# A change to a kernel

A Trainium2 kernel in raw Bass. Each change is traced through the code before it is run; then its result is given, and at the end why.

## The inputs

From the reference program:

~~~python
D_MODEL = 2048
BATCH = 1
SEQ = 256
DEPTH = 2
CHUNK = 64
N_EVEN = (DEPTH + 1) // 2
N_ODD = DEPTH // 2
POOL_WIDTH = D_MODEL // 2
POOL_WINDOWS = (2, 4, 8, 16)
POOL_GROUP = POOL_WIDTH // len(POOL_WINDOWS)
GLA_HEADS = 4
GLA_DV = (D_MODEL // 2) // GLA_HEADS
GLA_DK = GLA_DV // 2
GLA_GATE_RANK = 16
GLA_TAU = 16.0
OFF_Q = POOL_WIDTH
OFF_K = OFF_Q + GLA_HEADS * GLA_DK
OFF_V = OFF_K + GLA_HEADS * GLA_DK
OFF_R = OFF_V + GLA_HEADS * GLA_DV
OFF_LR = OFF_R + GLA_HEADS * GLA_DV
P_AB = OFF_LR + GLA_GATE_RANK
MIX_AB = POOL_WIDTH + GLA_HEADS * GLA_DV
ATT_HEADS = 16
ATT_HEAD_DIM = D_MODEL // ATT_HEADS
ATT_PAST_CHUNKS = 8
REL_CLIP = 256
FFN_DIM = 5504
CONV_WIDTH = 3
ALPHA = (2.0 * DEPTH) ** 0.25
BETA = (8.0 * DEPTH) ** -0.25
LN_EPS = 1e-5
kernel_name = "hybrid_pool_gla_chunkattn_deepnorm_adaln"
_drawn_inputs = setup_inputs
def setup_inputs(seed: int = 0) -> dict:
    key = jax.random.key(seed)
    ks = jax.random.split(key, 20)
    D = D_MODEL
    def nrm(k, shape, scale):
        return jax.random.normal(k, shape, jnp.float32) * scale
    return {
        "x": nrm(ks[0], (BATCH, SEQ, D), 1.0),
        "c": nrm(ks[1], (BATCH, D), 1.0),
        "w_ada": nrm(ks[2], (DEPTH, D, 6 * D), 0.2 * D ** -0.5),
        "b_ada": nrm(ks[3], (DEPTH, 6 * D), 0.01),
        "ln_g": 1.0 + nrm(ks[4], (DEPTH, 2, D), 0.02),
        "ln_b": nrm(ks[5], (DEPTH, 2, D), 0.02),
        "w_in_ab": nrm(ks[6], (N_EVEN, D, P_AB), D ** -0.5),
        "w_gate_lr": nrm(ks[7], (N_EVEN, GLA_GATE_RANK, GLA_HEADS * GLA_DK), GLA_GATE_RANK ** -0.5),
        "b_gate": nrm(ks[8], (N_EVEN, GLA_HEADS * GLA_DK), 0.1),
        "gla_norm_g": 1.0 + nrm(ks[9], (N_EVEN, GLA_HEADS * GLA_DV), 0.02),
        "w_pool": nrm(ks[10], (N_EVEN, len(POOL_WINDOWS), POOL_GROUP, POOL_GROUP), POOL_GROUP ** -0.5),
        "pool_scale": 1.0 + nrm(ks[11], (N_EVEN, POOL_WIDTH), 0.02),
        "w_out_ab": nrm(ks[12], (N_EVEN, MIX_AB, D), BETA * MIX_AB ** -0.5),
        "w_qkv": nrm(ks[13], (N_ODD, D, 3 * D), D ** -0.5),
        "rel_bias": nrm(ks[14], (N_ODD, ATT_HEADS, 2 * REL_CLIP + 1), 0.5),
        "w_o": nrm(ks[15], (N_ODD, D, D), BETA * D ** -0.5),
        "w_up": nrm(ks[16], (DEPTH, D, 2 * FFN_DIM), D ** -0.5),
        "conv_w": nrm(ks[17], (DEPTH, CONV_WIDTH, FFN_DIM), CONV_WIDTH ** -0.5),
        "conv_b": nrm(ks[18], (DEPTH, FFN_DIM), 0.02),
        "w_down": nrm(ks[19], (DEPTH, FFN_DIM, D), BETA * FFN_DIM ** -0.5),
    }
def setup_inputs(seed=0):
    import zlib
    import numpy as np
    out = dict(_drawn_inputs(seed))
    spreads = {}
    factors = {'b_ada': 5.477,
     'w_gate_lr': 3.425,
     'b_gate': 8.0,
     'gla_norm_g': 8.0,
     'pool_scale': 8.0,
     'conv_b': 8.0}
    for name, (base, spread) in spreads.items():
        noise = np.random.default_rng([zlib.crc32(name.encode()), seed]).standard_normal(out[name].shape)
        drawn = base * np.exp(spread * noise) if base else spread * noise
        out[name] = __import__('jax').numpy.asarray(drawn.astype(out[name].dtype))
    for name, factor in factors.items():
        out[name] = (out[name] * factor).astype(out[name].dtype)
    return out
~~~

## The kernel

This version passes the check below. Parts that the changes do not touch are left out, as marked.

~~~python
import concourse.bass as bass
from concourse import mybir
from contextlib import ExitStack
D = 2048
S = 256
P = 128
F = 5504
KT = D // P
NT = S // P
NCOL = 512
UNIT = 2048
CH = 64
POOL_W = D // 2
WINDOWS = (2, 4, 8, 16)
PG = POOL_W // len(WINDOWS)
GH, GDV, GDK, GRANK, GTAU = 4, 256, 128, 16, 16.0
OFF_Q = POOL_W
OFF_K = OFF_Q + GH * GDK
OFF_V = OFF_K + GH * GDK
OFF_R = OFF_V + GH * GDV
OFF_LR = OFF_R + GH * GDV
AH, AD = 16, 128
REL = 256
DEPTH = 2
ALPHA = (2.0 * DEPTH) ** 0.25
EPS = 1e-5
FT = F // P
# ... lines 28 to 31 left out
ADA_HALVES = KT // 2
CONST_COLS = 7 * P
BAND = 3 * P
def plan():
    four = (4, 4, 4, 4)
# ... lines 37 to 43 stand in the diff
        phases += [(layer, "up_a", FT_A // 2, four, 4),
                   (layer, "down_a", 4, (4, 4, 4, 4, 2, 2), 0 if last else 2),
                   (layer, "up_b", FT_B // 2 + 1, four, 0 if last else 5),
                   (layer, "down_b", 4, (4, 4, 4, 4, 4, 3), 0 if last else 2)]
    out, unit, chunk, block = {}, 0, 0, 8
    for layer, name, chunks, kts, blocks in phases:
# ... lines 50 to 55 left out
def build(nc, A, out):
# ... lines 57 to 60 left out
    PH = plan()
    ctx = ExitStack()
    with ctx:
# ... lines 64 to 74 left out
        ada_acc = place("ada_acc", [P, NCOL], region(NCOL * 4))
        gate = place("gate", [P, D], region(D * 4))
        r_u = region(2 * KT * S * 4)
        uhi = place("u_hi", [P, KT, S], r_u, f32r)
        ulo = place("u_lo", [P, KT, S], r_u + KT * S * 4, f32r)
# ... lines 80 to 86 left out
        mod = place("mod", [P, DEPTH * 96], region(DEPTH * 96 * 4))
# ... lines 88 to 113 left out
        w_lrh = place("w_lr_hi", [P, KT, GRANK], r_w + 40960 + 1024, f32r)
        w_lrl = place("w_lr_lo", [P, KT, GRANK], r_w + 40960 + 2048, f32r)
        lr = place("lr", [P, NT, GRANK], r_u + KT * S * 4 + 8 * S * 4 + 4096)
        lrT = place("lr_T", [GRANK, S], r_u + KT * S * 4 + 8 * S * 4 + 4096 + 128)
        w_g = place("w_gate", [GRANK, GH * GDK], r_s + 8192)
        acc_start = place("ada_acc_start", [P, NCOL], r_w + 40960)
# ... lines 120 to 126 stand in the diff
        prob = place("prob", [P, 2, 3 * P], r_s + 4096)
        probT = place("prob_T", [P, 2, 3 * P], r_s + 7168)
        def cst(i):
# ... lines 130 to 138 left out
        gbn = small[:, 64:112].rearrange("p (h s) -> p h s", h=8)
# ... lines 140 to 145 left out
        bank = [ctx.enter_context(nc.psum_tensor(f"bank{i}", [P, NCOL], f32)) for i in range(8)]
        T = bank[4:6]
        ada_p = bank[6]
        sems = {}
        def sem(name):
            if name not in sems:
                sems[name] = ctx.enter_context(nc.semaphore(name))
            return sems[name]
# ... lines 154 to 157 left out
        w_used = sem("w_used")
        acc_free = sem("acc_free")
# ... lines 160 to 162 left out
        a_out = sem("ada_out")
# ... lines 164 to 166 left out
        u32_done = sem("u32_done")
        u_hi_done = sem("u_hi_done")
        u_ready = sem("u_ready")
        U_FIRST, U_MIX, U_LN, U_ATT = 0, 8, {0: 16, 1: 24, 2: 48}, 32
        T_X, T_MIX, T_LN = 0, 8, {0: 16, 1: 24, 2: 32}
# ... lines 172 to 180 left out
        y_sum = sem("y_sum")
        y_done = sem("y_done")
        H0 = {"up_a": 0, "up_b": FT_A // 2}
# ... lines 184 to 196 stand in the diff
        block = ctx.enter_context(nc.Block())
        def pairs(e, lo, hi, body):
            n = (hi - lo) // 2
            assert 2 * n == hi - lo
# ... lines 201 to 203 left out
            elif n:
                with e.Fori(0, n) as i:
                    body(lo, i)
                    body(lo + 1, i)
        def ada_of(key, lo, c0, i):
            src = ADA.get((*key, lo))
            if src is None:
# ... lines 211 to 217 stand in the diff
        def unit_no(ph, c0, i, j):
            u = ph["unit"] + c0 * ph["n"] + j
            return u, u + 2 * ph["n"] * i
        def ada_rows(e, ns, acc, m, lo, hi):
            for r in range(lo, hi):
                half = r // 2
                if r % 2 == 0:
                    e.wait_ge(a_loaded[half % ADA_SLOTS], 32 * m + 16 * (half // ADA_SLOTS + 1))
                w = ada_w[:, half % ADA_SLOTS, r % 2, :]
                if r == 0:
                    ns.tensor_scalar(acc[:, :], w, silu_c[:, 0:1], None, ALU.mult).then_inc(a_step, 1)
                else:
                    e.wait_ge(a_step, m * KT + (A0 + r))
                    ns.scalar_tensor_tensor(acc[:, :], w, silu_c[:, r:r + 1], acc[:, :],
                                            ALU.mult, ALU.add).then_inc(a_step, 1)
        @block.sync
        def _(sp):
            def load_unit(ph, c0, i, j, halves):
                u, un = unit_no(ph, c0, i, j)
                sp.wait_ge(w_lo, un + 1)
                for dst, src in halves(raw[:, u % RAW_SLOTS, :]):
                    sp.dma_start(dst, src).then_inc(w_loaded[u % RAW_SLOTS], 16)
            def load_half(blk, half):
                layer, part, n, m = blk
                sp.wait_ge(a_step, m * KT + 2 * half + 2)
                w = A["w_ada"][layer].rearrange("(k p) (s n c) -> p k s n c", p=P, s=6, n=4)
                sp.dma_start(ada_w[:, half % ADA_SLOTS], w[:, 2 * half:2 * half + 2, part, n, :]
                             ).then_inc(a_loaded[half % ADA_SLOTS], 16)
            def phase(key, lo, hi, mix=False):
# ... lines 247 to 261 left out
                def body(c0, i):
                    beside, c = ada_of(key, lo, c0, i), 2 * i + c0
                    for j in range(ph["n"]):
                        k = ph["kts"][j]
                        if name in ("up_a", "up_b"):
                            load_unit(ph, c0, i, j, lambda r: [
                                (r.rearrange("p (k s f) -> p k s f", k=k, s=2)[:, :, s, :],
                                 w[:, 4 * j:4 * j + 4, s, c, :]) for s in range(2)])
                        else:
                            k0, cut = base + first[j], (k + 1) // 2
                            load_unit(ph, c0, i, j, lambda r: [
                                (r[:, a * NCOL:b * NCOL].rearrange("p (k n) -> p k n", n=NCOL),
                                 w[:, k0 + a:k0 + b, c, :]) for a, b in ((0, cut), (cut, k))])
                        if mix and j == 1 and c0 == lo and i == 0:
                            for blk in [GLA_FIRST] * (layer == 0) + [
                                    (*b, MIX_FIRST[layer] + n) for n, b in enumerate(MIX[layer])]:
                                for half in range(ADA_HALVES):
                                    load_half(blk, half)
                        if beside and j:
                            blk, row, n_rows = beside
                            so_far = after[ph["n"], n_rows // 2]
                            for half in range(so_far[j - 1], so_far[j]):
                                load_half(blk, row // 2 + half)
# ... lines 285 to 291 left out
            def gate_load(layer, part, uses):
                if uses:
                    sp.wait_ge(y_done, uses)
                sp.dma_start(gate[:, :], A["b_ada"][layer:layer + 1, part * D:(part + 1) * D].broadcast_to((P, D))
                             ).then_inc(sem("gate_in"), 16)
            def ln_load(s):
                layer, which = divmod(s, 2)
                if s:
                    sp.wait_ge(sem("ln_done"), s)
# ... lines 301 to 320 left out
            sp.dma_start(consts[:, :], A["consts"]).then_inc(sem("const_in"), 16)
            for half in range(ADA_HALVES):
                load_half((0, 0, 0, 0), half)
            row_list = [A["b_ada"][l] for l in range(DEPTH)]
            for l in range(DEPTH):
                row_list += [A["conv_w"][l, i] for i in range(3)] + [A["conv_b"][l]]
            row_list += [A["pool_scale"][0], A["gla_norm_g"][0]]
            for i, src in enumerate(row_list):
# ... lines 329 to 344 stand in the diff
            sp.dma_start(b_g[:, :], A["b_gate"][0:1, :].broadcast_to((P, GH * GDK))).then_inc(sem("gla_in"), 16)
            sp.dma_start(band[:, :, :], A["band"]).then_inc(sem("pool_in"), 16)
            for g in range(4):
                sp.dma_start(w_pool[:, g], A["w_pool"][0, g].rearrange("(k p) n -> p k n", p=P)
# ... lines 349 to 355 left out
            sp.wait_ge(sem("ln_done"), 2)
# ... lines 357 to 363 left out
            sp.wait_ge(sem("att_s"), AH)
# ... lines 365 to 368 left out
            for n in range(4):
                sp.wait_ge(sem("ln_chunk"), 13 + n)
                sp.dma_start(out_v[:, :, n * NCOL:(n + 1) * NCOL], x[:, :, n * NCOL:(n + 1) * NCOL]
                             ).then_inc(sem("out_done"), 16)
            sp.wait_ge(sem("out_done"), 4 * 16)
        @block.scalar
        def _(act):
            def hi_unit(ph, c0, i, j, width):
                u, un = unit_no(ph, c0, i, j)
                act.wait_ge(w_loaded[u % RAW_SLOTS], 32 * (u // RAW_SLOTS + 1) + 16 * ph["n"] * i)
                if u >= HL_SLOTS:
                    act.wait_ge(wh_used, un - 1)
                    act.wait_ge(w_lo, un + (RAW_SLOTS - 1))
                nc.scalar.activation(whi[:, u % HL_SLOTS, 0:width], raw[:, u % RAW_SLOTS, 0:width], ACT.Copy
                                     ).then_inc(w_hi, 1)
            def steps(key, lo, hi, mid=None, tail=None, more=True):
                ph = PH[key]
                def body(c0, i):
                    own = 2 if key[1] == "up_b" and c0 == 11 else ph["n"]
                    for j in range(2, own + 2):
                        if j >= own and not more and c0 == hi - 1:
                            continue
                        width = ph["kts"][j] * NCOL if j < own else UNIT
                        hi_unit(ph, c0, i, j, width)
                        if j == 2 and mid:
                            mid(c0, i)
                    if tail:
                        tail(c0, i)
                if hi - lo == 1 or not more:
                    for c in range(lo, hi):
                        body(c, 0)
                else:
                    pairs(act, lo, hi, body)
            def chunk_end(key, c0, i):
                ph = PH[key]
                own = 2 if key[1] == "up_b" and c0 == 11 else ph["n"]
                act.wait_ge(w_used, unit_no(ph, c0, i, own)[1])
            def copy_out(dst, key):
                def tail(c0, i):
                    chunk_end(key, c0, i)
                    for t in range(NT):
                        ins = nc.scalar.activation(dst(t, c0, i), bank[2 * (c0 % 2) + t][:, :], ACT.Copy)
                    ins.then_inc(acc_free, 1)
                return tail
            def piece(g, t, src, kt, scale=None, bias=None, src_sbuf=False):
                act.wait_ge(u_ready, g + 1)
                slot = t % 2 if isinstance(t, int) else 0
                for k in range(2):
                    ins = nc.scalar.activation(u32[:, slot, k * S:(k + 1) * S], src(k), ACT.Identity,
                                               scale=scale(k), bias=bias(k) if bias else 0.0)
                ins.then_inc(u32_done, 1)
                act.wait_ge(u32_done, g + 1)
                if not src_sbuf:
                    pass
                nc.scalar.activation(uhi[:, kt:kt + 2, :], u32[:, slot, :].rearrange("p (k s) -> p k s", k=2),
                                     ACT.Copy).then_inc(u_hi_done, 1)
            act.wait_ge(sem("c_T"), 1)
            nc.scalar.activation(silu_c[:, :], bank[2][:, 0:KT], ACT.Silu).then_inc(sem("silu_c"), 1)
            for v in range(8):
                act.wait_ge(t_full, T_X + v + 1)
# ... lines 429 to 453 stand in the diff
            act.wait_ge(acc_free, 2 + 8)
            for t in range(NT):
                nc.scalar.activation(z[:, t, OFF_R:OFF_LR], z[:, t, OFF_R:OFF_LR], ACT.Silu).then_inc(sem("silu_r"), 1)
            def pool_T(g):
                if g >= 2:
                    act.wait_ge(t_full, T_MIX + g - 1)
# ... lines 460 to 462 left out
            def mix_piece(v, col):
                act.wait_ge(t_full, T_MIX + v + 1)
                act.wait_ge(u_ready, U_MIX + v + 1)
# ... lines 466 to 469 left out
                act.wait_ge(t_free, 2 + T_MIX + v + 1)
                nc.scalar.activation(uhi[:, 2 * v:2 * v + 2, :], u32[:, v % 2, :].rearrange("p (k s) -> p k s", k=2),
                                     ACT.Copy).then_inc(u_hi_done, 1)
# ... lines 473 to 483 left out
            nc.scalar.activation(kdec[:, :, :], kdec[:, :, :], ACT.Exp, scale=-1.0).then_inc(sem("ls"), 1)
            act.wait_ge(sem("ls"), 2)
            nc.scalar.activation(kdec[:, :, :], kdec[:, :, :], ACT.Ln, bias=1.0).then_inc(sem("ls"), 1)
            act.wait_ge(sem("qk_T"), 1)
            for j in range(2):
                nc.scalar.activation(qdT[:, 2 * j:2 * j + 2, :], bank[j].rearrange("p (h s) -> p h s", h=2), ACT.Copy,
                                     scale=float(GDK) ** -0.5)
# ... lines 491 to 497 left out
            for j in range(2):
                nc.scalar.activation(bank[j][:, :], bank[2 + j][:, :], ACT.Exp, scale=-1.0).then_inc(sem("exp_b"), 1)
# ... lines 500 to 507 left out
            def ln_and_u(s, shift):
# ... lines 509 to 512 left out
                for v in range(8):
                    act.wait_ge(t_full, T_LN[s] + v + 1)
                    act.wait_ge(u_ready, U_LN[s] + v + 1)
# ... lines 516 to 524 left out
            def hidden(layer, name, c0, i, nf=2):
# ... lines 526 to 529 left out
                for k in range(nf):
                    ins = nc.scalar.activation(gc[:, k, :], T[1][:, k * S:(k + 1) * S], ACT.Identity,
                                               scale=cols[:, bass.ds(col + 2 * FT + k, 1)],
                                               bias=cols[:, bass.ds(col + 3 * FT + k, 1)])
# ... lines 534 to 539 left out
            def mlp(layer):
                for name in ("up_a", "up_b"):
# ... lines 542 to 549 left out
                    for c in range(last, last + 1):
                        if name == "up_b":
# ... lines 552 to 558 left out
                            ins.then_inc(acc_free, 1)
# ... lines 560 to 568 left out
            for s in range(AH + 3):
# ... lines 570 to 584 left out
                if s >= 3:
                    h = s - 3
                    act.wait_ge(sem("att_o"), h + 1)
                    nc.scalar.activation(uhi[:, h, :], bank[2 + h % 2][:, 0:S], ACT.Copy).then_inc(u_hi_done, 1)
# ... lines 589 to 593 left out
        def _(dve):
# ... lines 595 to 599 left out
            def lo_unit(ph, c0, i, j, width):
                u, un = unit_no(ph, c0, i, j)
                dve.wait_ge(w_hi, un + 1)
                if u >= HL_SLOTS:
                    dve.wait_ge(w_used, un - 1)
                nc.vector.tensor_tensor(wlo[:, u % HL_SLOTS, 0:width], raw[:, u % RAW_SLOTS, 0:width],
                                        whi[:, u % HL_SLOTS, 0:width].bitcast(f32), ALU.subtract).then_inc(w_lo, 1)
            def ada_evac(blk):
                layer, part, n, m = blk
                dve.wait_ge(a_sum, m + 1)
                if part in (2, 5):
                    dve.wait_ge(sem("gate_in"), 16 * GATE_NO[layer, part])
                    to = gate[:, bass.ds(n * NCOL, NCOL)]
                    nc.vector.scalar_tensor_tensor(to, ada_p[:, :], 1.0, to, ALU.add, ALU.add).then_inc(a_out, 1)
                else:
                    at = bass.ds(n * 4 + (96 * layer + KT * part), 4)
                    nc.vector.scalar_tensor_tensor(mod[:, at], ada_p[:, 0:4], 1.0 if part in (1, 4) else 0.0,
                                                   cols[:, at], ALU.add, ALU.add).then_inc(a_out, 1)
            mixed = {0: 0, 1: 0}
            def mix_rows(layer, n):
                for r in range(mixed[layer], mixed[layer] + n):
                    k, row = divmod(r, KT)
                    ada_rows(dve, nc.vector, mix_accs[layer][k], MIX_FIRST[layer] + k, row, row + 1)
                mixed[layer] += n
            def ada_evac_mix(layer):
                dve.wait_ge(a_sum, MIX_FIRST[layer] + len(MIX[layer]))
                for part in sorted({b[1] for b in MIX[layer]}):
                    mine = [k for k, b in enumerate(MIX[layer]) if b[1] == part]
                    to = 96 * layer + KT * part + 4 * MIX[layer][mine[0]][2]
# ... lines 629 to 632 left out
                ins.then_inc(a_out, len(MIX[layer]))
            def steps(key, lo, hi, mid=None, tail=None, more=True):
                ph = PH[key]
                split = {(4, 16): (6, 5, 5, 0), (4, 8): (3, 3, 2, 0), (6, 8): (2, 2, 2, 1, 1, 0)}
                def body(c0, i):
                    beside = ada_of(key, lo, c0, i)
                    own = 2 if key[1] == "up_b" and c0 == 11 else ph["n"]
                    for j in range(2, own + 2):
                        if j < own or more or c0 != hi - 1:
                            lo_unit(ph, c0, i, j, ph["kts"][j] * NCOL if j < own else UNIT)
                        if j == 2 and mid:
                            mid(c0, i)
                        if beside:
                            blk, row, n_rows = beside
                            now = split[ph["n"], n_rows]
                            row += sum(now[:j - 2])
                            ada_rows(dve, nc.vector, ada_acc, blk[3], row, row + now[j - 2])
                    if tail:
                        tail(c0, i)
                    if beside and beside[1] + beside[2] == KT:
                        ada_evac(beside[0])
# ... lines 654 to 658 left out
            def u_lo(g, dst_kt, slot):
                dve.wait_ge(u_hi_done, g + 1)
                nc.vector.tensor_tensor(ulo[:, dst_kt, :], u32[:, slot, :].rearrange("p (k s) -> p k s", k=2),
                                        uhi[:, dst_kt, :].bitcast(f32), ALU.subtract).then_inc(u_ready, 1)
            def y_out(key, first, stats):
                ph = PH[key]
                def tail(c0, i):
                    y = Y0[key] + c0 + 2 * i
                    cs = bass.ds(2 * NCOL * i + c0 * NCOL, NCOL)
                    dve.wait_ge(w_used, unit_no(ph, c0, i, ph["n"])[1])
# ... lines 669 to 671 left out
                    ins.then_inc(acc_free, 1)
                    dve.wait_ge(acc_free, ph["chunk"] + c0 + 2 * i + 3)
# ... lines 674 to 683 left out
                    else:
                        nc.vector.tensor_copy(t1[:, 0:1], mod[:, 0:1]).then_inc(y_done, 1)
# ... lines 686 to 693 left out
            def layer_norm(s, last):
# ... lines 695 to 716 left out
                if not last:
# ... lines 718 to 720 left out
                    nc.vector.tensor_copy(t1[:, 0:1], mod[:, 0:1]).then_inc(sem("ln_done"), 1)
# ... lines 722 to 763 left out
            nc.vector.memset(var[:, 0:1], 0.0).then_inc(a_out, 1)
            nc.vector.memset(var[:, 1:2], 0.0).then_inc(u_ready, 2)
            nc.vector.memset(sd[:, 0:1], 0.0).then_inc(t_free, 2)
            nc.vector.memset(sd[:, 1:2], 0.0).then_inc(acc_free, 2)
            nc.vector.memset(rs[:, 0:1], 0.0).then_inc(h_mul, 1)
            def start_acc(b):
                return acc_start if b % 2 else ada_acc
            dve.wait_ge(sem("silu_c"), 1)
            ada_rows(dve, nc.vector, ada_acc, 0, 0, KT)
            dve.wait_ge(sem("rows_T"), 1)
            nc.vector.tensor_copy(cols[:, 0:2 * 96 + 4 * FT], bank[0][:, 0:2 * 96 + 4 * FT]).then_inc(sem("cols_in"), 1)
# ... lines 775 to 795 stand in the diff
                                    ).then_inc(sem("lr_lo"), 1)
            ada_rows(dve, nc.vector, ada_acc, GLA_FIRST[3], 0, KT)
            dve.wait_ge(sem("lr"), 1)
            nc.vector.tensor_copy(lr[:, :, :], bank[7][:, 0:NT * GRANK].rearrange("p (t r) -> p t r", t=NT)
# ... lines 800 to 804 left out
            def mix_lo(v):
                u_lo(U_MIX + v, slice(2 * v, 2 * v + 2), v % 2)
# ... lines 807 to 826 left out
            dve.wait_ge(t_full, T_MIX + 4)
# ... lines 828 to 844 left out
            dve.wait_ge(sem("sc_zero"), 1)
            for t in range(NT):
                for h in range(GH):
                    ins = nc.vector.copy_predicated(scT[:, t, h, :], sum_inc.bitcast(i32),
                                                    bank[6 + t][:, h * P:(h + 1) * P])
            ins.then_inc(sem("scores_out"), 1)
            mix_rows(0, 14)
            dve.wait_ge(sem("outer"), 1)
            for j in range(2):
                ins = nc.vector.tensor_copy(state[:, 0, 2 * j:2 * j + 2, :],
                                            bank[j].rearrange("p (h v) -> p h v", h=2))
            link(ins)
            for c in (1, 2):
                for h in range(GH):
                    to = state[:, 1, h, :] if c == 1 else state3[:, h, :]
                    ins = nc.vector.scalar_tensor_tensor(to, state[:, c - 1, h, :], decay[:, h, c:c + 1],
                                                         bank[2 * c + h // 2][:, (h % 2) * GDV:(h % 2 + 1) * GDV],
                                                         ALU.mult, ALU.add)
                if c == 1:
                    link(ins)
            ins.then_inc(sem("states"), 1)
            mix_rows(0, 14)
            dve.wait_ge(sem("gla_o"), 1)
            for q in range(8):
                t, h = divmod(q, GH)
                ins = nc.vector.bn_stats(gbn[:, q, :], bank[2 * t + h // 2][:, (h % 2) * GDV:(h % 2 + 1) * GDV])
            link(ins)
            for q in range(8):
                ins = nc.vector.bn_aggr(gmv[:, q, :], gbn[:, q, :])
            link(ins)
            nc.vector.tensor_scalar(gvar, gmv[:, :, 1], EPS, None, ALU.add).then_inc(sem("gla_var"), 1)
            dve.wait_ge(sem("gla_var"), 1)
            rstd(gvar, gsd, grs, gt, "gla_var", "gla_sd", 1)
            dve.wait_ge(sem("silu_r"), 2)
            for q in range(8):
                t, h = divmod(q, GH)
                ins = nc.vector.scalar_tensor_tensor(
                    z[:, t, OFF_Q + h * GDV:OFF_Q + (h + 1) * GDV], bank[2 * t + h // 2][:, (h % 2) * GDV:(h % 2 + 1) * GDV],
                    gmv[:, q, 0:1], z[:, t, OFF_R + h * GDV:OFF_R + (h + 1) * GDV], ALU.subtract, ALU.mult)
            link(ins)
            for h in range(GH):
                for t in range(NT):
                    o = z[:, t, OFF_Q + h * GDV:OFF_Q + (h + 1) * GDV]
                    ins = nc.vector.tensor_scalar(o, o, grs[:, t * GH + h:t * GH + h + 1], None, ALU.mult)
                ins.then_inc(sem("y_b"), 1)
            dve.wait_ge(sem("y_b"), 4)
            ada_evac_mix(0)
            for v in range(4, 8):
                mix_lo(v)
            steps((0, "out"), 0, 4, tail=y_out((0, "out"), True, True))
            layer_norm(0, False)
            mlp(0)
            layer_norm(1, False)
            steps((1, "qkv"), 0, 4)
            steps((1, "qkv"), 4, 8)
            steps((1, "qkv"), 8, 12)
            for s in range(1, AH + 3):
# ... lines 902 to 923 left out
                if s >= 3:
                    h = s - 3
                    dve.wait_ge(u_hi_done, U_ATT + h + 1)
                    nc.vector.tensor_tensor(ulo[:, h, :], bank[2 + h % 2][:, 0:S], uhi[:, h, :].bitcast(f32),
                                            ALU.subtract).then_inc(u_ready, 1)
# ... lines 929 to 933 left out
        def _(pe):
            def unit(ph, c0, i, j, parts, u_of, first, last, banks, after=None, late=None):
                u, un = unit_no(ph, c0, i, j)
                pe.wait_ge(w_hi, un + 1)
                if after is not None:
                    pe.wait_ge(u_ready, after)
# ... lines 940 to 942 left out
                for n, (k, kt) in enumerate(parts):
                    if late is not None and kt == late[0]:
                        pe.wait_ge(h_lo, late[1])
# ... lines 946 to 958 left out
                ins.then_inc(w_used, 1)
            def ada_sum_mix(layer):
                m = MIX_FIRST[layer]
                pe.wait_ge(a_step, (m + len(MIX[layer])) * KT + A0)
                pe.wait_ge(a_out, m + 1)
                to = ada_p if layer == 0 else T[0]
                for n, acc in enumerate(mix_accs[layer]):
                    for q in range(4):
                        ins = nc.tensor.matmul(to[:, 4 * n + q:4 * n + q + 1], acc[:, q * P:(q + 1) * P],
                                               ones[:, 0:1], start=True, stop=True)
                ins.then_inc(a_sum, len(MIX[layer]))
            def ada_sum(blk, acc=ada_acc):
                layer, part, n, m = blk
                pe.wait_ge(a_step, m * KT + (A0 + KT))
                pe.wait_ge(a_out, m + 1)
                if part in (2, 5):
                    ins = nc.tensor.matmul(ada_p[:, :], ones, acc[:, :], start=True, stop=True)
                else:
                    for q in range(4):
                        ins = nc.tensor.matmul(ada_p[:, q:q + 1], acc[:, q * P:(q + 1) * P], ones[:, 0:1],
                                               start=True, stop=True)
                ins.then_inc(a_sum, 1)
            def chunks(key, lo, hi, u_of=(uhi, ulo), u_from=None, mid=None, late=None):
                ph = PH[key]
                start = [sum(ph["kts"][:j]) for j in range(ph["n"])]
                def body(c0, i):
                    small = key[1] == "up_b" and c0 == 11
                    n = 2 if small else ph["n"]
                    pe.wait_ge(acc_free, ph["chunk"] + c0 + 2 * i + 1)
                    banks = bank[2 * (c0 % 2):2 * (c0 % 2) + 2]
                    for j in range(n):
                        k0, kn = (8 * j, 8) if small else (start[j], ph["kts"][j])
                        unit(ph, c0, i, j, [(k, k0 + k) for k in range(kn)], u_of, j == 0, j == n - 1, banks,
                             None if u_from is None else u_from + (k0 + kn) // 2, late)
                        if j == 0 and mid:
                            mid(c0, i)
                    beside = ada_of(key, lo, c0, i)
                    if beside and beside[1] + beside[2] == KT:
                        ada_sum(beside[0])
                if hi - lo == 1:
                    body(lo, 0)
                else:
                    pairs(pe, lo, hi, body)
            def hidden_T(layer, name, c0, i, nf=2):
                q = H_LAYER * layer + H0[name] + c0 + 2 * i
                pe.wait_ge(acc_free, PH[layer, name]["chunk"] + c0 + 2 * i + 3)
# ... lines 1005 to 1011 left out
            def mlp(layer, u_from):
                for name in ("up_a", "up_b"):
# ... lines 1014 to 1024 left out
                    kt = 2 * last
                    chunks((layer, "down" + name[2:]), 0, 4, u_of=(hhi, hlo), late=(kt, done))
                    u_from = None
            def channels_T(src, base, v):
                pe.wait_ge(t_free, base + v + 1)
                for k in range(2):
                    for t in range(NT):
                        ins = nc.tensor.transpose(T[v % 2][:, k * S + t * P:k * S + (t + 1) * P], src(t, 2 * v + k), ident)
                ins.then_inc(t_full, 1)
# ... lines 1034 to 1040 left out
            for i, size in enumerate(sizes[:-1]):
                if i == 6:
                    at = 0
                to = bank[0 if i < 6 else 1]
                ins = nc.tensor.transpose(to[:, at:at + size], rows[0:size, i, :], ident[0:size, 0:size])
                at += size
            ins.then_inc(sem("rows_T"), 1)
            ada_sum((0, 0, 0, 0))
# ... lines 1049 to 1058 stand in the diff
                for kt in range(KT):
                    uh, ul = uhi[:, kt, t * P:(t + 1) * P], ulo[:, kt, t * P:(t + 1) * P]
                    to = bank[7][:, t * GRANK:(t + 1) * GRANK]
                    nc.tensor.matmul(to, uh, w_lrh[:, kt, :], start=kt == 0, stop=False)
                    nc.tensor.matmul(to, uh, w_lrl[:, kt, :], start=False, stop=False)
# ... lines 1064 to 1066 left out
            pe.wait_ge(acc_free, 2 + 8)
# ... lines 1068 to 1076 left out
            def pool_map(g):
                pe.wait_ge(t_free, T_MIX + g + 1)
# ... lines 1079 to 1095 left out
            pe.wait_ge(a_out, MIX_FIRST[0] + 1)
# ... lines 1097 to 1123 left out
            pe.wait_ge(t_free, 2 + T_MIX + 4)
            for c in range(3):
                t, r = c // 2, slice(c % 2 * CH, (c % 2 + 1) * CH)
                for h in range(GH):
                    ins = nc.tensor.matmul(bank[2 * c + h // 2][:, (h % 2) * GDV:(h % 2 + 1) * GDV],
                                           kdec[r, t, h * GDK:(h + 1) * GDK],
                                           z[r, t, OFF_V + h * GDV:OFF_V + (h + 1) * GDV], start=True, stop=True)
            ins.then_inc(sem("outer"), 1)
            pe.wait_ge(sem("scores_out"), 1)
            pe.wait_ge(sem("states"), 1)
            for t in range(NT):
                for h in range(GH):
                    to = bank[2 * t + h // 2][:, (h % 2) * GDV:(h % 2 + 1) * GDV]
                    ins = nc.tensor.matmul(to, scT[:, t, h, :], z[:, t, OFF_V + h * GDV:OFF_V + (h + 1) * GDV],
                                           start=True, stop=False, skip_group_check=True)
                    for c in (2 * t, 2 * t + 1):
                        if c:
                            st = state[:, c - 1, h, :] if c < 3 else state3[:, h, :]
                            r = slice(c % 2 * CH, (c % 2 + 1) * CH)
                            ins = nc.tensor.matmul(to[r, :], qdT[:, h, c * CH:(c + 1) * CH], st, start=False,
                                                   stop=True, skip_group_check=True)
            ins.then_inc(sem("gla_o"), 1)
            for v in range(4, 8):
                pe.wait_ge(sem("y_b"), v - 3)
                channels_T(lambda t, k: z[:, t, OFF_Q + (k - 8) * P:OFF_Q + (k - 7) * P], T_MIX, v)
            ada_sum_mix(0)
            chunks((0, "out"), 0, 4, u_from=2 + U_MIX)
            def ln_T(s):
                for v in range(8):
                    pe.wait_ge(sem("ln_chunk"), 4 * s + v // 2 + 1)
                    channels_T(lambda t, k: x[:, t, k * P:(k + 1) * P], T_LN[s], v)
            ln_T(0)
            mlp(0, 2 + U_LN[0])
            ln_T(1)
            chunks((1, "qkv"), 0, 4, u_from=2 + U_LN[1])
# ... lines 1159 to 1161 left out
            pe.wait_ge(acc_free, 2 + C_QKV)
            pe.wait_ge(t_free, 2 + T_LN[1] + 8)
            pe.wait_ge(a_out, MIX_FIRST[1] + 1)
            pe.wait_ge(sem("toep_in"), 16)
            for s in range(AH + 3):
# ... lines 1167 to 1188 left out
                if 2 <= s <= AH + 1:
# ... lines 1190 to 1193 left out
                    for j in range(3):
                        to = (0, P, 2 * P)[(0, 1, 2)[j]]
# ... lines 1196 to 1199 left out
                if s >= 3:
                    h = s - 3
                    pe.wait_ge(sem("att_pT_out"), h + 1)
                    if h >= 2:
                        pe.wait_ge(u_ready, 2 + U_ATT + h - 1)
# ... lines 1205 to 1209 left out
            pe.wait_ge(u_ready, 2 + U_ATT + AH)
# ... lines 1211 to 1248 left out
~~~

## The check

Each version is built for the chip and then run in the instruction-level simulator with its race detector on. The run must end, and the outputs must be finite and agree with the reference within bounds. A version can fail by a data race, a semaphore race, a deadlock, NaN or inf, wrong values, a read of memory that it has not written, or a refusal by the build. The simulator fills memory that was never written with NaN and refuses most reads of bytes that still belong to an earlier tile. The race detector takes semaphore waits and drains, with what follows from them, as order. Queue order serves between TensorE's matmuls and transposes, except in the row-tile case below; on another engine it does not order a compute instruction's write after an earlier compute instruction's read, whatever the distance. It also counts as data races, when nothing orders them, two engines on one PSUM bank and 32-partition quadrant, reads included; two matmuls from different row tiles of one tiling mode into one bank and quadrant; and two Pool instructions in which different Q7 cores both read or both write the same 16 partitions, the cores being counted from each operand's start partition. A wait on an engine's compute instruction covers its earlier compute instructions. Most reads of SBUF or PSUM bytes last written under another tensor's name are refused, padding included.

## Change 1, to the kernel above

~~~diff
--- before.py
+++ after.py
@@ -37,7 +37,7 @@
     phases = []
     for layer in range(DEPTH):
         if layer % 2 == 0:
-            phases += [(layer, "in", 8, four, 4), (layer, "mix", 0, four, 6), (layer, "out", 4, four, 2)]
+            phases += [(layer, "in", 8, four, 3), (layer, "mix", 0, four, 7), (layer, "out", 4, four, 2)]
         else:
             phases += [(layer, "qkv", 12, four, 6), (layer, "mix", 0, four, 3), (layer, "o", 4, four, 2)]
         last = layer == DEPTH - 1
@@ -120,7 +120,7 @@
         acc_gla = place("ada_acc_gla", [P, 8, NCOL], r_aux)
         acc_att = [place("ada_acc_att0", [P, NCOL], r_s + 10240),
                    place("ada_acc_att1", [P, NCOL], r_u + (KT - 2) * S * 4)]
-        mix_accs = {0: [acc_gla[:, 7, :], ada_acc] + [acc_gla[:, k, :] for k in range(3)], 1: [ada_acc] + acc_att}
+        mix_accs = {0: [acc_gla[:, 7, :], ada_acc] + [acc_gla[:, k, :] for k in range(4)], 1: [ada_acc] + acc_att}
         b_g = place("b_gate", [P, GH * GDK], r_s + 10240)
         dT = place("pool_T", [P, 2, 2, S], r_s + 4096)
         qkT = place("qk_T", [P, 2, 2 * S], r_s)
@@ -184,13 +184,13 @@
         H_LAYER = FT_A // 2 + FT_B // 2 + 1
         Y0 = {(0, "out"): 0, (0, "down_a"): 4, (0, "down_b"): 8, (1, "o"): 12, (1, "down_a"): 16,
               (1, "down_b"): 20}
-        ADA = {(0, "in", 0): (0, 2, 0, 1), (0, "in", 4): (0, 2, 2, 1), (0, "out", 0): (0, 4, 2, 1),
+        ADA = {(0, "in", 2): (0, 2, 0, 1), (0, "in", 4): (0, 2, 1, 1), (0, "out", 0): (0, 4, 2, 1),
                (0, "up_a", 1): (0, 5, 0, 1), (0, "down_a", 0): (1, 1, 0, 1), (0, "up_b", 1): (1, 0, 0, 1),
                (0, "up_b", 9): (1, 4, 0, 1),
                (0, "down_b", 0): (1, 1, 2, 1), (1, "qkv", 0): (1, 3, 0, 1), (1, "qkv", 4): (1, 2, 0, 1),
                (1, "qkv", 8): (1, 2, 2, 1), (1, "o", 0): (1, 3, 2, 1), (1, "up_a", 1): (1, 5, 0, 1)}
-        MIX = {0: [(0, 3, 1), (0, 3, 2), (0, 3, 3), (0, 4, 0), (0, 4, 1)], 1: [(1, 4, n) for n in range(1, 4)]}
-        GLA_FIRST = (0, 3, 0, PH[0, "mix"]["block"])
+        MIX = {0: [(0, 3, 0), (0, 3, 1), (0, 3, 2), (0, 3, 3), (0, 4, 0), (0, 4, 1)], 1: [(1, 4, n) for n in range(1, 4)]}
+        GLA_FIRST = (0, 2, 3, PH[0, "mix"]["block"])
         MIX_FIRST = {0: PH[0, "mix"]["block"] + 1, 1: PH[1, "mix"]["block"]}
         GATE_NO = {(0, 2): 1, (0, 5): 2, (1, 2): 3, (1, 5): 4}
         ROW_SRC = 13
@@ -211,7 +211,7 @@
                 return None
             layer, part, n0, rate = src
             at = i if rate == 1 else 2 * i + (c0 - lo)
-            before = lo // 2 if rate == 1 else lo
+            before = lo // 2 - (key[1] == "in") if rate == 1 else lo
             rows_here = KT // 2 * rate
             return ((layer, part, n0 + at, PH[key]["block"] + before + at),
                     (c0 - lo) * rows_here if rate == 1 else 0, rows_here)
@@ -329,16 +329,20 @@
                 sp.dma_start(rows[0:src.shape[0] // P, i, :], src.rearrange("(r c) -> r c", c=P)
                              ).then_inc(sem("rows_in"), 16)
             for half in range(ADA_HALVES):
-                load_half((0, 0, 1, 1), half)
+                load_half((0, 1, 0, 1), half)
             sp.dma_start(x[:, :, :], A["x"][0].rearrange("(t p) n -> p t n", p=P)).then_inc(sem("x_in"), 16)
-            for n in (2, 3):
-                for half in range(ADA_HALVES):
-                    load_half((0, 0, n, n), half)
-            with sp.Fori(0, 4) as n:
-                for half in range(ADA_HALVES):
-                    load_half((0, 1, n, n + 4), half)
+            w_in = A["w_in_ab"][0][:, 0:OFF_LR].rearrange("(k p) (c n) -> p k c n", p=P, n=NCOL)
+            for g in range(4):
+                for b in (2 * g, 2 * g + 1):
+                    if g:
+                        for half in range(ADA_HALVES):
+                            load_half((0, b % 2, b // 2, b), half)
+                for c in range(2):
+                    load_unit(PH[0, "in"], 0, 0, 2 * g + c, lambda r: [
+                        (r[:, a * NCOL:(a + 2) * NCOL].rearrange("p (k n) -> p k n", n=NCOL),
+                         w_in[:, 4 * g + a:4 * g + a + 2, c, :]) for a in (0, 2)])
             gate_load(0, 2, 0)
-            phase((0, "in"), 0, 4)
+            phase((0, "in"), 2, 4)
             sp.dma_start(w_lr[:, :, :], A["w_in_ab"][0][:, OFF_LR:OFF_LR + GRANK].rearrange("(k p) n -> p k n", p=P)
                          ).then_inc(sem("lr_in"), 16)
             sp.dma_start(w_g[:, :], A["w_gate_lr"][0]).then_inc(sem("gla_in"), 16)
@@ -429,25 +433,32 @@
                 nc.scalar.activation(xT[:, 2 * v:2 * v + 2, :], T[v % 2].rearrange("p (k s) -> p k s", k=2), ACT.Copy
                                      ).then_inc(t_free, 1)
             act.wait_ge(t_free, 2 + T_X + 8)
-            with act.Fori(0, 4) as n:
-                act.wait_ge(a_out, n + 6)
+            ph_in = PH[0, "in"]
+            for n in range(4):
+                act.wait_ge(a_out, 2 * n + 3)
                 for b in range(2):
-                    g = 2 * n + b
-                    act.wait_ge(u_ready, g + 1)
+                    v = 2 * n + b
+                    act.wait_ge(u_ready, v + 1)
                     for k in range(2):
-                        kt = 4 * n + (2 * b + k)
+                        kt = 2 * v + k
                         ins = nc.scalar.activation(u32[:, b, k * S:(k + 1) * S], xT[:, kt, :], ACT.Identity,
-                                                   scale=mod[:, bass.ds(kt + KT, 1)], bias=mod[:, bass.ds(kt, 1)])
+                                                   scale=mod[:, kt + KT:kt + KT + 1], bias=mod[:, kt:kt + 1])
                     ins.then_inc(u32_done, 1)
-                    act.wait_ge(u32_done, g + 1)
-                    nc.scalar.activation(uhi[:, bass.ds(4 * n + 2 * b, 2), :],
+                    act.wait_ge(u32_done, v + 1)
+                    nc.scalar.activation(uhi[:, 2 * v:2 * v + 2, :],
                                          u32[:, b, :].rearrange("p (k s) -> p k s", k=2), ACT.Copy
                                          ).then_inc(u_hi_done, 1)
-            hi_unit(PH[0, "in"], 0, 0, 0, UNIT)
-            hi_unit(PH[0, "in"], 0, 0, 1, UNIT)
+                for c in range(2):
+                    hi_unit(ph_in, 0, 0, 2 * n + c, UNIT)
             def z_at(t, c0, i):
                 return z[:, t, bass.ds(2 * NCOL * i + c0 * NCOL, NCOL)]
-            steps((0, "in"), 0, 4, tail=copy_out(z_at, (0, "in")))
+            for c in range(2):
+                hi_unit(ph_in, 2, 0, c, UNIT)
+                act.wait_ge(w_used, 7 + c)
+                for t in range(NT):
+                    ins = nc.scalar.activation(z_at(t, c, 0), bank[2 * c + t][:, :], ACT.Copy)
+                ins.then_inc(acc_free, 1)
+            steps((0, "in"), 2, 4, tail=copy_out(z_at, (0, "in")))
             steps((0, "in"), 4, 8, tail=copy_out(z_at, (0, "in")))
             act.wait_ge(sem("lr_in"), 16)
             nc.scalar.activation(w_lrh[:, :, :], w_lr[:, :, :], ACT.Copy).then_inc(sem("lr_hi"), 1)
@@ -775,21 +786,19 @@
             nc.vector.tensor_copy(cols[:, 2 * 96 + 4 * FT:n_cols], bank[1][:, 0:n_cols - 2 * 96 - 4 * FT]
                                   ).then_inc(sem("cols_in"), 1)
             dve.wait_ge(sem("cols_in"), 2)
-            with dve.Fori(0, 2) as i:
-                for b in (1, 2):
-                    ada_rows(dve, nc.vector, start_acc(b), b + 2 * i, 0, KT)
-                    ada_evac((0, 0, b - 1 + 2 * i, b - 1 + 2 * i))
-            for b in range(5, 10):
+            for b in range(1, 10):
                 if b < 8:
                     ada_rows(dve, nc.vector, start_acc(b), b, 0, KT)
-                if b >= 6:
-                    for v in (2 * (b - 6), 2 * (b - 6) + 1):
+                if b <= 8:
+                    ada_evac((0, (b - 1) % 2, (b - 1) // 2, b - 1))
+                if b >= 3 and b % 2:
+                    for v in (b - 3, b - 2):
                         u_lo(v, slice(2 * v, 2 * v + 2), v % 2)
-                if b <= 8:
-                    ada_evac((0, 1, b - 5, b - 1))
-            lo_unit(PH[0, "in"], 0, 0, 0, UNIT)
-            lo_unit(PH[0, "in"], 0, 0, 1, UNIT)
-            steps((0, "in"), 0, 4)
+                    for v in (b - 3, b - 2):
+                        lo_unit(PH[0, "in"], 0, 0, v, UNIT)
+            lo_unit(PH[0, "in"], 2, 0, 0, UNIT)
+            lo_unit(PH[0, "in"], 2, 0, 1, UNIT)
+            steps((0, "in"), 2, 4)
             steps((0, "in"), 4, 8)
             dve.wait_ge(sem("lr_hi"), 1)
             nc.vector.tensor_tensor(w_lrl[:, :, :], w_lr[:, :, :], w_lrh[:, :, :].bitcast(f32), ALU.subtract
@@ -1049,10 +1058,16 @@
             pe.wait_ge(sem("x_in"), 16)
             for v in range(8):
                 channels_T(lambda t, k: x[:, t, k * P:(k + 1) * P], T_X, v)
-            for b in range(1, 8):
-                ada_sum((0, b // 4, b % 4, b), acc_start if b % 2 else ada_acc)
             pe.wait_ge(sem("cols_in"), 2)
-            chunks((0, "in"), 0, 4, u_from=2 + U_FIRST)
+            for b in range(1, 10):
+                if b < 8:
+                    ada_sum((0, b % 2, b // 2, b), acc_start if b % 2 else ada_acc)
+                if b >= 3 and b % 2:
+                    g = (b - 3) // 2
+                    for c in range(2):
+                        unit(PH[0, "in"], 0, 0, 2 * g + c, [(k, 4 * g + k) for k in range(4)], (uhi, ulo), g == 0,
+                             g == 3, bank[2 * c:2 * c + 2], 2 + U_FIRST + 2 * g + 2)
+            chunks((0, "in"), 2, 4)
             chunks((0, "in"), 4, 8)
             pe.wait_ge(sem("lr_lo"), 1)
             for t in range(NT):
~~~

### Trace

1. The diff, hunk by hunk.
 - plan: "in" goes from 4 to 3 ada blocks beside it, "mix" of layer 0 from 6 to 7; the total is unchanged.
 - mix_accs[0]: gains acc_gla[:, 3, :], so six accumulators.
 - ADA: "in" entries now (2: gate n=0) and (4: gate n=1,2). MIX[0] gains (0,3,0). GLA_FIRST becomes (0,2,3).
 - ada_of: "before" drops by 1 for "in".
 - sync: start blocks reordered to alternate shift and scale, interleaved with units 0..7 of w_in; phase runs from 2.
 - scalar: u pieces unrolled; hi_unit per piece; chunks 0 and 1 copied out by hand.
 - vector: start loop with ada_evac, u_lo, lo_unit; then units 8, 9.
 - tensor: ada_sum interleaved with unit calls; chunks from 2.

2. Block numbers. Start blocks are 0..7, "in" starts at 8. Key lo=2: before = 2//2 - 1 = 0, rate 1, at = i, with i=0 only, so block 8 with part 2, n=0. Key lo=4: before = 1, i=0,1, so blocks 9 and 10 with n=1, 2. GLA_FIRST is PH[0,"mix"]["block"] = 8+3 = 11, part 2, n=3. MIX_FIRST = 12, six blocks 12..17; "out" starts at 11+7 = 18. Before the change: 8..11, GLA 12, mix 13..17, out 18. The counts agree. Other keys with "in"? key[1] for the others is "out", "up_a" and so on, so unaffected.

3. Coverage of parts for layer 0. Parts 0 and 1: blocks b=0..7 are (0, b%2, b//2). Part 2: 0, 1, 2, 3. Part 3: 0..3 in MIX. Part 4: 0, 1 in MIX, 2 and 3 by "out". All present; (0,3,0) was GLA_FIRST before.

4. GLA_FIRST is now a gate block. Its vector rows run `ada_rows(dve, nc.vector, ada_acc, GLA_FIRST[3], 0, KT)`. A gate block uses bank 6 in full (512 columns), where a modulation block uses 4 columns. ada_sum for GLA_FIRST lies in left-out lines (1064 to 1066 is three lines). If it is `ada_sum(GLA_FIRST)`, it reads part 2, so writes ada_p, bank 6. Evacuation: also left out (800 to 804); ada_evac(GLA_FIRST) handles part 2 by its branch. Bank 6 later holds scores in `bank[6 + t]`; a_out waits at `pe.wait_ge(a_out, MIX_FIRST[0] + 1)` = 13, that is memset 1 plus 12 blocks 0..11. Ordered.
 The load of block 11 is `[GLA_FIRST] * (layer == 0)` in the phase with mix=True at j=1; the calling line is hidden but unaffected.

5. mix accumulators. `acc_gla[:, 3, :]`: acc_gla is [P, 8, 512] at r_aux. Which other tensors live in r_aux, in slots 3..6? The lines that place them are left out. Slot 7 and slots 0..2 were used. Does slot 3 hold something alive in the GLA stage? The out phase's tensors there are not printed. The name acc_gla is one tensor, so its own slots are not the issue; only an alias is. mix_rows: row totals must be 6*16 = 96. Printed calls: mix_rows(0, 14) twice, others hidden, and the diff changes none. Previously 5*16 = 80 rows were required.

6. Is the row total short? `mix_rows` has literal counts and the diff changes none. If the literals had summed to 80, then `mix_rows(0, n)` covers r in 0..79, and block 17 gets no rows: `pe.wait_ge(a_step, (m + len(MIX[layer])) * KT + A0)` = 18*16 + A0 would wait for a_step that never comes. Before the change: MIX_FIRST 13 plus 5 = 18, the same 288. Now GLA ends at 12*16 = 192 steps and the mix needs 96 steps.

 Total of a_step before the mix: 12 blocks, 192. Reaching 288 needs 96 rows. With 80 the value is 272, so the wait never passes. If some hidden call were written from len(MIX) the total would follow. The printed calls are 14 and 14; the hidden spans 800 to 804, 807 to 826 and 828 to 844 hold the others. Six calls of 14 give 84, not 80; five give 70 plus 10. A remainder call such as `mix_rows(0, KT * len(MIX[0]) - mixed[0])` could exist. The printed calls do not settle it, since the deciding lines are left out; in the last printed section no remainder call precedes ada_evac_mix. The counts 14 fit 80 as 14*5+10 or 96 as 14*6+12, with neither shown.

7. ada_evac_mix takes `4 * MIX[layer][mine[0]][2]` and, in its hidden lines, likely columns 4*mine. Part 3 mine = 0..3 with n 0..3, contiguous; part 4 mine = 4, 5 with n=0, 1. Contiguous columns; ada_p columns to 24. Sound. Constants: wait a_sum, MIX_FIRST + len = 18; ada_sum increments: 12 + 6. Agrees.

8. Sync order against deadlock. Slots: load_half waits a_step >= m*16 + 2*half + 2; with memset preload A0 this lags ADA_SLOTS halves. The queue: blocks 0, 1, x, then g=0: `if g` skips block loads, unit 0 and unit 1; g=1: blocks 2 and 3, units 2, 3; and so on to blocks 6, 7, units 6, 7.
 load_unit waits w_lo >= un+1, prefilled by an initial value RAW_SLOTS; hi_unit's `w_lo, un + (RAW_SLOTS - 1)` at unit u means unit u-2 done with HL_SLOTS 2, so the initial is RAW_SLOTS (u-1 units done). Unit u's load needs unit u+1-RAW_SLOTS done.

9. Does a raw load block an ada load needed by it? Units 0, 1 become lo after g=0's u_lo at b=3, which needs evac of blocks 0, 1, 2 (order at b=3: rows 3, evac 2, then u_lo). So unit 0's lo needs rows of blocks 2 and 3, loaded after units 0, 1. Fine if RAW_SLOTS >= 2. Units 2, 3 are loaded after blocks 2, 3; they need slots. With RAW_SLOTS 2, unit 2 waits for unit 0's lo, which needs blocks 2, 3 only: loaded earlier. Units 4, 5 wait for units 2, 3 (b=5), needing blocks 4, 5, loaded before them. Units 6, 7 need units 4, 5 at b=7, blocks 6, 7 loaded earlier. No cycle for RAW_SLOTS >= 2.

10. w_loaded: load_unit makes two DMAs, 32 per unit; here `for a in (0, 2)` also two. Slices: a*512 to (a+2)*512, k=2. Kts 4*g+a, matching unit parts k0=4g. Column c in 0, 1. hi_unit's wait `32 * (u // RAW_SLOTS + 1)` with i=0. unit_no(ph, 0, 0, j) for j=0..7 gives unit+j; "in" unit 0. Units 8.. from c0=2: 0+2*4=8. Agrees. The lambda closes over g, c but is called at once.

11. Scalar. `act.wait_ge(a_out, 2*n+3)`: initial 1 plus blocks 0..2n+1 evacuated means 2n+3. n=0: blocks 0 (shift 0), 1 (scale 0). mod columns kt 0..3 for n=0: kt = 2v+k up to 3. Right. u32 slot b at v>=2: wait u_ready >= v+1, initial 2, so u_lo of v-2 done. Vector u_lo at b=3 handles v=0, 1; needs u_hi of them, which wait a_out 3: evac block 1 occurs at b=2. Good. For n=3: a_out 9, evac block 7 at b=8; u_lo at b=9. Good. `rows b-3, b-2` at b=3,5,7,9: v = 0..7.
 hi_unit 2n+c needs, for u >= 2, `wh_used, un-1` (unit u-2's matmuls on whi done) and w_lo. PE unit u needs u_ready 2+2g+2, given by u_lo before lo. At b=3 vector: u_lo 0, 1 then lo units 0, 1. Scalar order: pieces 0, 1, hi 0, 1, then pieces 2, 3. Vector lo waits w_hi. Fine.

12. PE: ada_sum(b) waits a_out b+1: blocks up to b-1 evacuated. At b=3: ada_sum 3 needs a_step of block 3 and evac 2, both before vector's u_lo at b=3. Then units 0, 1. b=4: ada_sum 4 needs evac 3 at vector b=4, after vector's lo 0, 1. No cycle. Accumulator reuse: vector rows of block b into the buffer of b-2; evac b-2 occurred in iteration b-1, whose a_sum wait covers the read. b=1 runs in the iteration before evac 0; different buffer. acc_start sits in r_w + 40960; w_lr_hi starts at +1024 there, written by scalar after lr_in, long after. But raw, whi or wlo in r_w? The region below 40960 presumably holds three arrays; 40960 = 5*8192, a unit is 8 KiB, so five slots below and a sixth at 40960, +8192. acc_start lies on that sixth slot's bytes if r_w spans it, yet w_lr too lies there.

13. That sixth-slot question: w_lr and w_lr_hi at +40960 are used after "in" while next-phase unit loads may run, so that space is not a stream slot unless r_w's tail is spare. acc_start was formerly done before... formerly units were preloaded by SP without hi/lo work while acc_start was live; hi/lo came after block 7. The declaration lines are left out, so a clash is not established; w_lr loads wait on nothing visible about streaming, suggesting it is a separate tail.

14. Bank checks. Chunks 0, 1 use banks 0..3. Bank 0, 1 held rows_T, read by DVE copies to cols; PE waits cols_in 2. Bank 2 held c_T, read by act silu before a long chain: PE unit 1 (bank 2, 3) follows u_ready that follows. T banks 4, 5 are apart. Accumulation over g: start at g==0, stop at g==3, two chunks in separate banks. Good. acc_free: chunk 2 waits "chunk"+2+1 = 3, initial 2, so chunk 0 copied out. Scalar waits w_used 7 and 8: initial w_used? `chunk_end` waits unit_no(ph, c0, i, own) = count of units, so no initial. Unit 6 is the last of chunk 0, so w_used 7; unit 7, 8. Good.
 hi_unit(2,0,c) for unit 8 requires wh_used 7 and w_lo 7 done; interleaved with copy_out. Unit 9 requires wh_used 8. The body from c0=2: j in 2..5, unit 10.. with unit 8, 9 prior. Consistent with vector's lo of 8, 9, then steps.

15. steps (2,4) with hi-lo=2: pairs n=1, handled by the hidden branch (n==1?) or Fori of one trip. ada_of lo=2, c0 2, 3: row (c0-lo)*8 = 0, 8. Sync phase(2,4) loads units of c0=2, j from 0; ada at j>=1. Gate evac waits gate_in 16, loaded before. Block 8 rows use ada_acc: block 7 used acc_start, block 6 ada_acc, evacuated. Good.

16. Weighing: everything printed balances; the one place resting on unseen lines is the mix row total, where 96 rows are now needed and no printed call was edited. acc_gla slot 3 also rests on unseen placing. A deliberate author's literal 14s, unedited, fit 96 if six calls carry 84 and a remaining call sizes itself. The riskiest visible new access is the unit matmul on uhi pieces, closed by `2 + U_FIRST + 2 * g + 2`. The forecast is a pass, with a deadlock at the mix wait as the main alternative.

Verdict before the run: it passes the check (chance of passing: 66 in 100).

### Result

The version deadlocked.

~~~text
DeadlockException: Deadlock detected!
simulate(): machine quiescent with 14 timeline(s) still parked — deadlock:
  Core 0: DVE waits for PE, PE waits for DVE.
  The program has branches, so an instruction said to be still to come may never run.
  Core 0: DVE is stuck at I-6250 (TensorScalarPtr, kernel.py:641): ada_summed (Sem114) is 12 and must be >= 18. PE I-10585 (Matmult, kernel.py:976) would add 6, but comes 24 instructions after I-10561, where PE is stuck; 12 more instructions would add to it.
  Core 0: PE is stuck 
~~~

## Trying a fix

Step 6 found this. DVE holds `ada_summed` at 12, needing 18; PE's adding 6 is `ada_sum_mix(0)`, stuck at its first matmul, likely on `a_step` (message cut there). The literal `mix_rows` counts stop at 80. The sixth block's 16 rows are missing; adding them last leaves earlier timing intact.

~~~diff
--- before.py
+++ after.py
@@ -898,4 +898,5 @@
                 ins.then_inc(sem("y_b"), 1)
             dve.wait_ge(sem("y_b"), 4)
+            mix_rows(0, KT * len(MIX[0]) - mixed[0])
             ada_evac_mix(0)
             for v in range(4, 8):
~~~

The call issues whatever rows of layer 0 remain, so `a_step` reaches the count that `ada_sum_mix(0)` awaits, whatever the hidden literals sum to. SP has already queued block 17 and needs nothing later from DVE for it. The new risk is the first write to `acc_gla[:, 3, :]`, whose aliases are unseen; coming after `gla_o` and `y_b` makes their readers likely finished. A second hidden fault remains possible. Chance of passing: 83 in 100.

The patched version passed the check.

The run confirms that the missing rows were the fault and that a late first write to `acc_gla[:, 3, :]` works; it was not run on a chip. The patch cures the fault: it issues the 16 missing rows, before `ada_evac_mix(0)` and so before `mix_lo(4)`. Had the left-out calls already brought the total to 96, it would have added nothing and the deadlock would have stayed. "stuck at its first matmul" is false: of 24 matmuls ending at I-10585, the first is I-10562. "already queued block 17 and needs nothing later from DVE" overstates: `load_half` still waits on `a_step`, which DVE's rows raise, and whether its last halves need the added rows depends on `ADA_SLOTS` and `A0`, whose lines are left out.

## Why change 1 failed

The deciding rule comes from the code: a wait passes only if enough increments exist. Before the change, five blocks of `KT` rows and the unedited `mix_rows` calls agreed, and that protected `ada_sum_mix(0)`. A chip would hang too: the Trainium skill's page on debugging hangs names unsatisfiable semaphore waits as a cause.

The trace in hindsight. Step 6 reached the fault: "With 80 the value is 272, so the wait never passes." It then left this open by supposing a hidden remainder call, and step 16 went further with "six calls carry 84 and a remaining call sizes itself". No printed line supports such a call.

The passing kernel fixed its own total at 80. Fewer rows would have left `ada_sum_mix(0)` short. An 81st row would have made `divmod(r, KT)` give k = 5, outside its five-entry `mix_accs[0]`. That rules out the literal total of 96 that step 6 treated as open for unedited calls. The two visible calls for layer 0, `mix_rows(0, 14)` each, are literals, the diff touches none, and no call follows the second one before `ada_evac_mix(0)`. The missing rows were therefore the natural reading, and a self-adjusting call was the exception needing evidence.

Step 7's `a_sum` count of 18 was right as a target, but the six increments come only after the wait of step 6. The start-up and semaphore counts of steps 8 to 15 do not explain the deadlock. Step 8 has one index off by one: with the initial value it infers, the load of unit u needs unit u - RAW_SLOTS done, not u + 1 - RAW_SLOTS, and step 9 uses the right one.

To carry over. When a change lengthens a work list that sets a semaphore target, total the counts that produce the increments. An earlier passing version shows that the old target was met; where more rows would also have failed, as here, it fixes the old total, and unedited literals with that total leave a raised target unmet.
